# Router logits computed as four column-tiled partial sums in one PSUM bank, then folded and transposed by a matmul with a four-block identity

A Trainium2 kernel in raw Bass, reviewed for correctness before it was run.

## The reference

~~~python
import jax, jax.numpy as jnp
from jax import lax
import numpy as np
D_MODEL = 1024
BATCH = 1
SEQ = 256
DEPTH = 1
DEC_BATCH = 8
DEC_SEQ = 16
PAST_LEN = 128
CHUNK = 64
D_RNN = D_MODEL
N_LRU_BLOCKS = 16
LRU_BLOCK = D_RNN // N_LRU_BLOCKS
CONV_WIDTH = 4
LRU_C = 8.0
MLP_CHUNK = 128
N_MLP_GROUPS = 4
MLP_GROUP_DIM = D_MODEL // 8
D_MLP = N_MLP_GROUPS * MLP_GROUP_DIM
SPLITS = (D_RNN, 2 * D_RNN, 2 * D_RNN + D_MLP, 2 * D_RNN + 2 * D_MLP, 2 * D_RNN + 2 * D_MLP + D_MODEL)
N_IN = 2 * D_RNN + 2 * D_MLP + 2 * D_MODEL
N_EXPERTS = 32
TOP_K = 4
D_EXPERT = D_MODEL
SWIGLU_LIMIT = 7.0
SWIGLU_ALPHA = 1.702
MOE_BLOCK = 128
RMS_EPS = 1e-6
LN_EPS = 1e-5
kernel_name = "hawk_gmlp_moe_streaming_step"
def rms_norm(x, g):
    xf = x.astype(jnp.float32)
    y = xf * lax.rsqrt(jnp.mean(xf * xf, axis=-1, keepdims=True) + RMS_EPS)
    return (y * g.astype(jnp.float32)).astype(x.dtype)
def layer_norm(x, g, b):
    xf = x.astype(jnp.float32)
    mu = jnp.mean(xf, axis=-1, keepdims=True)
    xc = xf - mu
    y = xc * lax.rsqrt(jnp.mean(xc * xc, axis=-1, keepdims=True) + LN_EPS)
    return (y * g.astype(jnp.float32) + b.astype(jnp.float32)).astype(x.dtype)
def causal_conv(xb, buf, conv_w, conv_b):
    S = xb.shape[1]
    xp = jnp.concatenate([buf.astype(xb.dtype), xb], axis=1)
    y = conv_b
    for k in range(CONV_WIDTH):
        y = y + xp[:, k:k + S] * conv_w[k]
    return y, xp[:, -(CONV_WIDTH - 1):]
def rg_lru(xc, h0, start, w_rg, b_rg, w_ig, b_ig, lru_lambda):
    B, S, _ = xc.shape
    xblk = xc.reshape(B, S, N_LRU_BLOCKS, LRU_BLOCK)
    r = jax.nn.sigmoid((jnp.einsum('bshi,hij->bshj', xblk, w_rg).reshape(B, S, D_RNN) + b_rg).astype(jnp.float32))
    i = jax.nn.sigmoid((jnp.einsum('bshi,hij->bshj', xblk, w_ig).reshape(B, S, D_RNN) + b_ig).astype(jnp.float32))
    log_a = -LRU_C * r * jax.nn.softplus(-lru_lambda.astype(jnp.float32))
    a = jnp.exp(log_a)
    mult = jnp.sqrt(jnp.maximum(1.0 - jnp.exp(2.0 * log_a), 0.0))
    pos = start + jnp.arange(S)
    mult = jnp.where((pos == 0)[None, :, None], 1.0, mult)
    bterm = mult * i * xc.astype(jnp.float32)
    bterm = bterm.at[:, 0].add(a[:, 0] * h0.astype(jnp.float32))
    def combine(left, right):
        a1, b1 = left
        a2, b2 = right
        return a1 * a2, a2 * b1 + b2
    _, h = lax.associative_scan(combine, (a, bterm), axis=1)
    return h, h[:, -1]
def chunk_spatial_mix(v, w_s, b_s):
    B, S = v.shape[0], v.shape[1]
    n_chunks = -(-S // MLP_CHUNK)
    pad = n_chunks * MLP_CHUNK - S
    vp = jnp.pad(v, ((0, 0), (0, pad), (0, 0), (0, 0)))
    vp = vp.reshape(B, n_chunks, MLP_CHUNK, N_MLP_GROUPS, MLP_GROUP_DIM)
    mask = jnp.tril(jnp.ones((MLP_CHUNK, MLP_CHUNK), dtype=bool))
    ws = jnp.where(mask[None], w_s, 0)
    out = jnp.einsum('gts,bcsgd->bctgd', ws, vp) + b_s.T[None, None, :, :, None]
    return out.reshape(B, n_chunks * MLP_CHUNK, N_MLP_GROUPS, MLP_GROUP_DIM)[:, :S]
def mixer(xn, conv_buf, h0, start, w_in, conv_w, conv_b, w_rg, b_rg, w_ig, b_ig, lru_lambda,
          ln_v_g, ln_v_b, w_s, b_s, w_proj_a, w_proj_b, w_out):
    B, S, _ = xn.shape
    z = xn @ w_in
    xa, ga, u, v, gate_a, gate_b = jnp.split(z, SPLITS, axis=-1)
    xc, new_buf = causal_conv(xa, conv_buf, conv_w, conv_b)
    h, h_last = rg_lru(xc, h0, start, w_rg, b_rg, w_ig, b_ig, lru_lambda)
    ya = (h * jax.nn.gelu(ga.astype(jnp.float32))).astype(xn.dtype) @ w_proj_a
    u = jax.nn.gelu(u)
    v = layer_norm(jax.nn.gelu(v), ln_v_g, ln_v_b)
    vmix = chunk_spatial_mix(v.reshape(B, S, N_MLP_GROUPS, MLP_GROUP_DIM), w_s, b_s).reshape(B, S, D_MLP)
    yb = (u * vmix) @ w_proj_b
    merged = jax.nn.sigmoid(gate_a) * ya + jax.nn.sigmoid(gate_b) * yb
    return merged @ w_out, new_buf, h_last, v
def moe(x2d, w_router, b_router, w_gate_up, b_gate_up, w_down, b_down):
    T, D = x2d.shape
    n_assign = T * TOP_K
    n_blocks = -(-(n_assign + N_EXPERTS * (MOE_BLOCK - 1)) // MOE_BLOCK)
    n_rows = n_blocks * MOE_BLOCK
    logits = (x2d @ w_router + b_router).astype(jnp.float32)
    top_logits, top_idx = lax.top_k(logits, TOP_K)
    gates = jax.nn.softmax(top_logits, axis=-1)
    flat_e = top_idx.reshape(-1).astype(jnp.int32)
    order = jnp.argsort(flat_e)
    sorted_e = flat_e[order]
    counts = jnp.bincount(flat_e, length=N_EXPERTS)
    padded = (counts + MOE_BLOCK - 1) // MOE_BLOCK * MOE_BLOCK
    grp_start = jnp.cumsum(counts) - counts
    pad_end = jnp.cumsum(padded)
    pad_start = pad_end - padded
    dest = pad_start[sorted_e] + jnp.arange(n_assign) - grp_start[sorted_e]
    row_tok = jnp.full((n_rows,), T, jnp.int32).at[dest].set((order // TOP_K).astype(jnp.int32))
    row_gate = jnp.zeros((n_rows,), jnp.float32).at[dest].set(gates.reshape(-1)[order])
    blk_exp = jnp.minimum(jnp.searchsorted(pad_end, jnp.arange(n_blocks) * MOE_BLOCK, side='right'), N_EXPERTS - 1)
    x_pad = jnp.concatenate([x2d, jnp.zeros((1, D), x2d.dtype)], axis=0)
    def expert_block(args):
        tok, e = args
        hb = x_pad[tok]
        gu = (hb @ w_gate_up[e] + b_gate_up[e]).astype(jnp.float32)
        gate, up = gu[:, :D_EXPERT], gu[:, D_EXPERT:]
        gate = jnp.minimum(gate, SWIGLU_LIMIT)
        up = jnp.clip(up, -SWIGLU_LIMIT, SWIGLU_LIMIT)
        act = (up + 1.0) * (gate * jax.nn.sigmoid(SWIGLU_ALPHA * gate))
        return (act.astype(x2d.dtype) @ w_down[e] + b_down[e]).astype(jnp.float32)
    outs = lax.map(expert_block, (row_tok.reshape(n_blocks, MOE_BLOCK), blk_exp))
    y = jnp.zeros((T + 1, D), jnp.float32).at[row_tok].add(outs.reshape(n_rows, D) * row_gate[:, None])
    return y[:T].astype(x2d.dtype)
def layer(x, conv_buf, h0, start, norm1_g, w_in, conv_w, conv_b, w_rg, b_rg, w_ig, b_ig, lru_lambda,
          ln_v_g, ln_v_b, w_s, b_s, w_proj_a, w_proj_b, w_out, norm2_g, w_router, b_router,
          w_gate_up, b_gate_up, w_down, b_down):
    B, S, D = x.shape
    mix, new_buf, h_last, v_rows = mixer(rms_norm(x, norm1_g), conv_buf, h0, start, w_in, conv_w, conv_b,
                                         w_rg, b_rg, w_ig, b_ig, lru_lambda, ln_v_g, ln_v_b, w_s, b_s,
                                         w_proj_a, w_proj_b, w_out)
    x = x + mix
    x = x + moe(rms_norm(x, norm2_g).reshape(B * S, D), w_router, b_router,
                w_gate_up, b_gate_up, w_down, b_down).reshape(B, S, D)
    return x, new_buf, h_last, v_rows
def setup_inputs(seed: int = 0) -> dict:
    key = jax.random.key(seed)
    ks = iter(jax.random.split(key, 40))
    def nrm(shape, scale):
        return jax.random.normal(next(ks), shape, jnp.float32) * scale
    u_a = jax.random.uniform(next(ks), (DEPTH, D_RNN), jnp.float32, minval=0.9, maxval=0.999)
    return {
        "x_prompt": nrm((BATCH, SEQ, D_MODEL), 1.0),
        "x_sample": nrm((DEC_BATCH, DEC_SEQ, D_MODEL), 1.0),
        "state_conv": nrm((DEPTH, DEC_BATCH, CONV_WIDTH - 1, D_RNN), 1.0),
        "state_h": nrm((DEPTH, DEC_BATCH, D_RNN), 0.5),
        "norm1_g": 1.0 + nrm((DEPTH, D_MODEL), 0.02),
        "w_in": nrm((DEPTH, D_MODEL, N_IN), D_MODEL ** -0.5),
        "conv_w": nrm((DEPTH, CONV_WIDTH, D_RNN), CONV_WIDTH ** -0.5),
        "conv_b": nrm((DEPTH, D_RNN), 0.01),
        "w_rg": nrm((DEPTH, N_LRU_BLOCKS, LRU_BLOCK, LRU_BLOCK), LRU_BLOCK ** -0.5),
        "b_rg": nrm((DEPTH, D_RNN), 0.01),
        "w_ig": nrm((DEPTH, N_LRU_BLOCKS, LRU_BLOCK, LRU_BLOCK), LRU_BLOCK ** -0.5),
        "b_ig": nrm((DEPTH, D_RNN), 0.01),
        "lru_lambda": jnp.log(u_a) - jnp.log1p(-u_a),
        "ln_v_g": 1.0 + nrm((DEPTH, D_MLP), 0.02),
        "ln_v_b": nrm((DEPTH, D_MLP), 0.01),
        "w_s": nrm((DEPTH, N_MLP_GROUPS, MLP_CHUNK, MLP_CHUNK), MLP_CHUNK ** -0.5),
        "b_s": 1.0 + nrm((DEPTH, N_MLP_GROUPS, MLP_CHUNK), 0.1),
        "w_proj_a": nrm((DEPTH, D_RNN, D_MODEL), D_RNN ** -0.5),
        "w_proj_b": nrm((DEPTH, D_MLP, D_MODEL), D_MLP ** -0.5),
        "w_out": nrm((DEPTH, D_MODEL, D_MODEL), D_MODEL ** -0.5),
        "norm2_g": 1.0 + nrm((DEPTH, D_MODEL), 0.02),
        "w_router": nrm((DEPTH, D_MODEL, N_EXPERTS), D_MODEL ** -0.5),
        "b_router": nrm((DEPTH, N_EXPERTS), 0.01),
        "w_gate_up": nrm((DEPTH, N_EXPERTS, D_MODEL, 2 * D_EXPERT), D_MODEL ** -0.5),
        "b_gate_up": nrm((DEPTH, N_EXPERTS, 2 * D_EXPERT), 0.01),
        "w_down": nrm((DEPTH, N_EXPERTS, D_EXPERT, D_MODEL), D_EXPERT ** -0.5),
        "b_down": nrm((DEPTH, N_EXPERTS, D_MODEL), 0.01),
        "final_norm_g": 1.0 + nrm((D_MODEL,), 0.02),
    }
def reference(x_prompt, x_sample, state_conv, state_h, norm1_g, w_in, conv_w, conv_b, w_rg, b_rg,
              w_ig, b_ig, lru_lambda, ln_v_g, ln_v_b, w_s, b_s, w_proj_a, w_proj_b, w_out, norm2_g,
              w_router, b_router, w_gate_up, b_gate_up, w_down, b_down, final_norm_g):
    yp, ys = x_prompt, x_sample
    conv_p, h_p, conv_s, h_s, v_s = [], [], [], [], []
    for l in range(DEPTH):
        lp = (norm1_g[l], w_in[l], conv_w[l], conv_b[l], w_rg[l], b_rg[l], w_ig[l], b_ig[l], lru_lambda[l],
              ln_v_g[l], ln_v_b[l], w_s[l], b_s[l], w_proj_a[l], w_proj_b[l], w_out[l], norm2_g[l],
              w_router[l], b_router[l], w_gate_up[l], b_gate_up[l], w_down[l], b_down[l])
        nb = yp.shape[0]
        yp, buf_p, hl_p, _ = layer(yp, jnp.zeros((nb, CONV_WIDTH - 1, D_RNN), yp.dtype),
                                   jnp.zeros((nb, D_RNN), jnp.float32), 0, *lp)
        conv_p.append(buf_p)
        h_p.append(hl_p)
        ys, buf_s, hl_s, v_rows = layer(ys, state_conv[l], state_h[l], PAST_LEN, *lp)
        conv_s.append(buf_s)
        h_s.append(hl_s)
        v_s.append(v_rows)
    y_prompt = rms_norm(yp, final_norm_g)
    y_sample = rms_norm(ys, final_norm_g)
    return (y_prompt, y_sample, jnp.stack(conv_p), jnp.stack(h_p), jnp.stack(conv_s), jnp.stack(h_s), jnp.stack(v_s))
_drawn_inputs = setup_inputs
def setup_inputs(seed=0):
    import zlib
    import numpy as np
    out = dict(_drawn_inputs(seed))
    spreads = {}
    factors = {'b_rg': 23.801,
     'b_ig': 15.854,
     'ln_v_g': 2.831,
     'ln_v_b': 4.607,
     'b_gate_up': 8.0,
     'b_down': 8.0,
     'final_norm_g': 9.685}
    for name, (base, spread) in spreads.items():
        noise = np.random.default_rng([zlib.crc32(name.encode()), seed]).standard_normal(out[name].shape)
        drawn = base * np.exp(spread * noise) if base else spread * noise
        out[name] = __import__('jax').numpy.asarray(drawn.astype(out[name].dtype))
    for name, factor in factors.items():
        out[name] = (out[name] * factor).astype(out[name].dtype)
    return out
~~~

## The kernel before

This version passed the check below.

Parts that the change does not touch are left out, as marked.

~~~python
from contextlib import ExitStack
import concourse.bass as bass
from concourse import mybir
ALU = mybir.AluOpType
ACT = mybir.ActivationFunctionType
F32 = mybir.dt.float32
F32R = mybir.dt.float32r
BF16 = mybir.dt.bfloat16
I32 = mybir.dt.int32
U32 = mybir.dt.uint32
AX_X = mybir.AxisListType.X
P = 128
D = 1024
CB = D // P
SEQ = 256
ST, SF = 8, 16
T = SEQ + ST * SF
TT = T // P
CW = 4
PADP = CW - 1 + SEQ
PADS = CW - 1 + SF
DM = 512
MG = DM // P
NE = 32
TOPK = 4
LIMIT, ALPHA = 7.0, 1.702
RMS_EPS, LN_EPS = 1e-6, 1e-5
KB = 4
UC = 512
MIX_RING = 2
RAW_RING = 4
MIX_SPLIT = 3
SPLIT_RING = 4
IN_CHUNKS = [5, 0, 1, 2, 3, 4, 6, 7, 8, 9]
NZ = len(IN_CHUNKS) - 1
Z_U = 2
PB_U = Z_U + 2 * NZ
PA_U = PB_U + 2
WO_U = PA_U + 4
MIX_U = WO_U + 4
EXP_U = 12
COMBINE_BANKS = ((2, 2), (1, 0), (0, 6))
GATHER_BANKS = (0, 2, 6, 0)
FAR = 1000.0
G1_R, CBIAS_R, BRG_R, BIG_R, LAM_R, CONVW_R = 0, 8, 16, 24, 32, 40
ROWS = CONVW_R + CW * CB
# ... lines 47 to 51 left out
):
    base = (nc.sbuf_base + 31) // 32 * 32
    with ExitStack() as ctx:
        def at(name, offset, shape, dt=F32):
            return nc.alloc_sbuf_tensor_at(name, shape, dt, offset=base + offset)
        def sem(name):
            return ctx.enter_context(nc.semaphore(name))
# ... lines 59 to 98 left out
        pick_t = at("pick_t", 169984, [P, 2, T], F32R)
        wr = at("wr", 173056, [P, CB, NE])
        sel = at("sel", 174080, [2 * NE, P], F32R)
        post = at("post", 174592, [NE, T], F32R)
        xpad = at("xpad", 176128, [P, CB, PADP + ST * PADS])
        yb_h = at("yb_h", 176128, [P, MG, T], F32R)
        yb_l = at("yb_l", 182272, [P, MG, T], F32R)
        bias_raw = at("bias_raw", 176128, [2 * NE, 2 * D])
        xnt = at("xnt", 176128, [P, CB, T])
        u = at("u", 189440, [P, MG, T])
        v = at("v", 195584, [P, TT, DM])
        y = at("y", 189440, [P, TT, D])
        lruw = at("lruw", 201728, [P, 2, CB, P])
        n2b = at("n2b", 201728, [P, D])
        fnb = at("fnb", 65536, [P, D])
        rows = at("rows", 209920, [ROWS, P])
        ident = at("ident", 210432, [P, P])
        iota_s = at("iota_s", 209920, [P, P])
        cols = at("cols", 210944, [P, ROWS])
        tri = at("tri", 211232, [P, P], BF16)
        small = at("small", 211488, [P, 320])
        pos = at("pos", 100352, [P, TT, NE])
        gat = at("gat", 100736, [P, TT, NE])
        h0 = small[:, 0:64].rearrange("p (c b) -> p c b", b=ST)
        st8 = small[:, 64:128]
        pack = at("pack", 100352, [P, CB, 36])
        ones_b = at("ones_b", 101504, [P, P], BF16)
        onehot = at("onehot", 101760, [2 * NE, NE])
        cnt_i = at("cnt_i", 101888, [1, 1], I32)
        slot_p = at("slot_p", 101920, [P, 1])
        pos_e = at("pos_e", 102112, [P, TT, 2])
        gslot = at("gslot", 101952, [P, 1])
        brb = at("brb", 101984, [P, NE])
        lg = at("lg", 126976, [P, TT, NE])
        mx = at("mx", 127360, [P, TT, 8])
        ix = at("ix", 127456, [P, TT, 8], U32)
        ixf = at("ixf", 127552, [P, TT, 8])
        ex = at("ex", 127648, [P, TT, 8])
        oh = at("oh", 127744, [P, TT, TOPK, NE])
        mask = at("mask", 129280, [P, TT, NE], BF16)
        maskf = at("maskf", 129472, [P, TT, NE])
        gat_t = at("gat_t", 129856, [3 * NE, T], F32R)
        gat3 = at("gat3", 131424, [P, TT, 3, NE])
        cnt = at("cnt", 131392, [1, 8])
        xn2 = at("xn2", 139264, [P, TT, D])
        squares = at("squares", 184320, [P, D])
        squares3 = at("squares3", 143360, [P, D])
        lam8 = small[:, 128:152]
        bn = small[:, 152:170].rearrange("p (t k) -> p t k", k=6)
        bnm = small[:, 170:176].rearrange("p (t k) -> p t k", k=2)
        rt = small[:, 192:256]
        ps = ctx.enter_context(nc.psum_tensor("ps", [P, 8, 512], F32))
        x_loaded, rows_loaded = [sem(f"x_loaded{t}") for t in range(TT)], sem("rows_loaded")
        lruw_loaded, ws_loaded, ln_loaded = sem("lruw_loaded"), sem("ws_loaded"), sem("ln_loaded")
        late_loaded, y_loaded, bias_loaded = sem("late_loaded"), sem("y_loaded"), sem("bias_loaded")
        fnb_loaded = sem("fnb_loaded")
        mix_landed = [sem(f"mix_landed{i}") for i in range(MIX_RING)]
        exp_landed = [sem(f"exp_landed{i}") for i in range(RAW_RING)]
        high_done, low_done, unit_used = sem("high_done"), sem("low_done"), sem("unit_used")
        const_ready, pool_step, dve_step = sem("const_ready"), sem("pool_step"), sem("dve_step")
        zeroed = sem("zeroed")
        squared, rstd_in, rstd_out, xs_ready = sem("squared"), sem("rstd_in"), sem("rstd_out"), sem("xs_ready")
        rows_turned, rows_copied, xs_turned, xn_high, xn_ready = (
            sem("rows_turned"), sem("rows_copied"), sem("xs_turned"), sem("xn_high"), sem("xn_ready"))
        lam_in, lam_exp, lam_ln_in, lam_ln, lam_ready = (
            sem("lam_in"), sem("lam_exp"), sem("lam_ln_in"), sem("lam_ln"), sem("lam_ready"))
        z_ready, z_evac, conv_done = sem("z_ready"), sem("z_evac"), sem("conv_done")
        gates_mm, gates_read, decay_ready, mult_in, mult_ready, lru_ready, scanned = (
            sem("gates_mm"), sem("gates_read"), sem("decay_ready"), sem("mult_in"), sem("mult_ready"),
            sem("lru_ready"), sem("scanned"))
        vmix_read = sem("vmix_read")
        v_mm, v_read, ln_in, ln_out, v_ready = sem("v_mm"), sem("v_read"), sem("ln_in"), sem("ln_out"), sem("v_ready")
        ws_turned, ws_ready, vmix_mm, yb_ready = sem("ws_turned"), sem("ws_ready"), sem("vmix_mm"), sem("yb_ready")
        pb_mm, pb_read, pa_mm, mrg_ready, wo_mm, y_ready = (
            sem("pb_mm"), sem("pb_read"), sem("pa_mm"), sem("mrg_ready"), sem("wo_mm"), sem("y_ready"))
        st_packed, st_turned, st_ready = sem("st_packed"), sem("st_turned"), sem("st_ready")
        sq2, r2_in, r2_out, xn2_ready, xn2_turned, xnt_ready, xn2_high = (
            sem("sq2"), sem("r2_in"), sem("r2_out"), sem("xn2_ready"), sem("xn2_turned"), sem("xnt_ready"),
            sem("xn2_high"))
        logits_mm, top_ready, top_exp, mask_ready, pos_mm, pos_ready, post_mm, route_ready = (
            sem("logits_mm"), sem("top_ready"), sem("top_exp"), sem("mask_ready"), sem("pos_mm"),
            sem("pos_ready"), sem("post_mm"), sem("route_ready"))
        zeros_ready = sem("zeros_ready")
        gat_ready, bd_mm = sem("gat_ready"), sem("bd_mm")
        ranks_ready, column_ready = sem("ranks_ready"), sem("column_ready")
        ranks_seen, column_seen = sem("ranks_seen"), sem("column_seen")
        pick_ready, pick_used, sel_ready, sel_used = (
            sem("pick_ready"), sem("pick_used"), sem("sel_ready"), sem("sel_used"))
        gathered, xt_ready, xt_low_ready, out_high, out_ready, pick_t_ready, combined, y_added = (
            sem("gathered"), sem("xt_ready"), sem("xt_low_ready"), sem("out_high"), sem("out_ready"), sem("pick_t_ready"),
            sem("combined"), sem("y_added"))
        clipped, up_clipped, silu_done, act_ready, act_turned, at_high, at_ready, gslot_ready = (
            sem("clipped"), sem("up_clipped"), sem("silu_done"), sem("act_ready"), sem("act_turned"), sem("at_high"),
            sem("at_ready"), sem("gslot_ready"))
        xn2_low, r3_mean = sem("xn2_low"), sem("r3_mean")
        sq3, r3_in, r3_out, out_final, stored = sem("sq3"), sem("r3_in"), sem("r3_out"), sem("out_final"), sem("stored")
        def halves(w):
            return w.rearrange("o (h j p) n -> (o h) p j n", j=KB, p=P)
        win, wpa, wpb, wout = halves(w_in), halves(w_proj_a), halves(w_proj_b), halves(w_out)
        wgu = w_gate_up.rearrange("o e (h j p) n -> (o e) h p j n", j=KB, p=P)
        wdn = w_down.rearrange("o e (h j p) n -> (o e) h p j n", j=KB, p=P)
        def mix_unit(n):
            if n < PB_U:
                c = IN_CHUNKS[n // 2]
                return win[n % 2][:, :, c * UC:(c + 1) * UC]
            if n < PA_U:
                c = n - PB_U
# ... lines 206 to 208 left out
        def exp_unit(e, m):
# ... lines 210 to 212 left out
            else:
                c, half, w = m % 2, (m - 8) // 2, wdn
            return w[bass.ds(e, 1), half, :, :, c * UC:(c + 1) * UC].rearrange("o p j n -> (o p) j n")
        def wait_part(eng, ready, parts, k, i, unit):
            if i < parts - 1:
# ... lines 218 to 223 left out
        def _(sp):
# ... lines 225 to 266 left out
            sp.wait_ge(low_done, rounds * (NE * EXP_U) + MIX_U)
            sp.dma_start(fnb[:], final_norm_g.rearrange("(o d) -> o d", o=1).broadcast_to([P, D])).then_inc(fnb_loaded, 16)
            sp.wait_ge(out_final, TT)
            sp.dma_start(y_prompt.rearrange("o (t p) d -> p (o t) d", p=P), y[:, 0:2, :]).then_inc(stored, 16)
# ... lines 271 to 273 left out
        def _(pool):
# ... lines 275 to 279 left out
            link(pool.memset(ident[:], 0.0))
            pool.affine_select(out=ident[:], in_=ident[:], compare_op=ALU.not_equal, fill=1.0, base=0,
                               pattern=[[-1, P]], channel_multiplier=1).then_inc(const_ready, 1)
            pool.memset(lruw[:], 0.0).then_inc(zeroed, 1)
            pool.memset(ws_raw[:, 1], 0.0).then_inc(zeroed, 1)
            pool.memset(xpad[:, :, 0:CW - 1], 0.0).then_inc(const_ready, 1)
            pool.wait_ge(zeroed, 2)
            pool.dma_start(ws_raw[:, 0], w_s.rearrange("o g t s -> t (o g) s")).then_inc(ws_loaded, 16)
            for b in range(ST):
                pool.dma_start(ws_raw[b * SF:(b + 1) * SF, 1, :, b * SF:(b + 1) * SF],
                               w_s[:, :, 0:SF, 0:SF].rearrange("o g t s -> t (o g) s")).then_inc(ws_loaded, 16)
            for k, w in enumerate((w_rg, w_ig)):
                for q in range(2):
                    pool.dma_start(lruw[64 * q:64 * q + 64, k, :, 64 * q:64 * q + 64],
                                   w.rearrange("o (c q) i j -> q i (o c) j", q=2)[q]).then_inc(lruw_loaded, 16)
            pool.dma_start(lng[:], ln_v_g.broadcast_to([P, DM])).then_inc(ln_loaded, 16)
            pool.dma_start(lnb[:], ln_v_b.broadcast_to([P, DM])).then_inc(ln_loaded, 16)
            pool.dma_start(bsb[:], b_s.broadcast_to([P, MG, P])).then_inc(ln_loaded, 16)
            link(pool.memset(tri[:], 1.0))
            link(pool.affine_select(out=tri[:], in_=tri[:], compare_op=ALU.is_gt, fill=0.0, base=0,
                                    pattern=[[1, P]], channel_multiplier=-1))
            link(pool.memset(ones_b[:], 1.0))
            for k in range(2):
                pool.wait_ge(ws_ready, k + 1)
                pool.affine_select(out=wst[:, k], in_=wst[:, k], compare_op=ALU.is_ge, fill=0.0, base=0,
                                   pattern=[[0, MG], [1, P]], channel_multiplier=-1).then_inc(const_ready, 1)
            pool.wait_ge(rows_copied, 1)
            link(pool.iota(iota_s[:], pattern=[[1, P]], base=0, channel_multiplier=0, allow_small_or_imprecise_dtypes=True))
            link(pool.iota(slot_p[:], pattern=[[0, 1]], base=0, channel_multiplier=1, allow_small_or_imprecise_dtypes=True))
            link(pool.memset(onehot[:], 0.0))
            link(pool.affine_select(out=onehot[:], in_=onehot[:], compare_op=ALU.not_equal, fill=1.0, base=0,
                                    pattern=[[-1, NE]], channel_multiplier=1))
            pool.affine_select(out=onehot[:], in_=onehot[:], compare_op=ALU.not_equal, fill=1.0, base=-NE,
                               pattern=[[-1, NE]], channel_multiplier=1).then_inc(const_ready, 1)
            pool.dma_start(brb[:], b_router.broadcast_to([P, NE])).then_inc(late_loaded, 16)
            pool.wait_ge(gates_mm, 4)
            pool.dma_start(n2b[:], norm2_g.broadcast_to([P, D])).then_inc(late_loaded, 16)
            pool.wait_ge(unit_used, PA_U)
            for k in range(2):
                pool.dma_start(bias_raw[k * NE:(k + 1) * NE, :], b_gate_up.rearrange("o e n -> (o e) n")).then_inc(bias_loaded, 16)
            pool.wait_ge(mrg_ready, CB)
            pool.dma_start(wr[:], w_router.rearrange("o (c p) e -> p (o c) e", p=P)).then_inc(late_loaded, 16)
            for k in range(3):
                pool.dma_start(bdn[k * NE:(k + 1) * NE, :], b_down.rearrange("o e n -> (o e) n")).then_inc(late_loaded, 16)
            pool.wait_ge(gat_ready, 1)
            pool.wait_ge(const_ready, 5)
            def next_ranks(r):
                pool.wait_ge(sel_used, r * NE + 1)
                pool.sem_inc(ranks_seen, 1)
                pool.tensor_scalar(pos[:], pos[:], -float(P), None, ALU.add)
                pool.tensor_scalar(post[:], post[:].bitcast(F32), -float(P), None, ALU.add).then_inc(ranks_ready, 1)
                pool.wait_ge(ranks_ready, r)
                pool.sem_inc(ranks_seen, 1)
            def pair(p_, g):
                pool.wait_ge(pick_used, p_ * 2 + 1)
                pool.tensor_copy(pos_e[:], pos[:, :, bass.ds(g * 2, 2)]).then_inc(column_ready, 1)
                pool.wait_ge(column_ready, p_ + 1)
                pool.sem_inc(column_seen, 1)
                for t in range(TT):
                    for x in range(2):
                        i_ = pool.tensor_scalar(pick[:, t, x, :], iota_s[:], pos_e[:, t, x:x + 1], None, ALU.is_equal)
                i_.then_inc(pick_ready, 1)
                for x in range(2):
                    pool.wait_ge(sel_used, p_ * 2 + (x + 1))
                    pool.tensor_copy(sel[:], onehot[:, bass.ds(g * 2 + x, 1)].broadcast_to([2 * NE, P])).then_inc(sel_ready, 1)
            with pool.Fori(0, NE // 2) as g:
                pair(g, g)
            rounds = pool.value_load(cnt_i[0:1, 0:1], min_val=1, max_val=TT)
            with pool.Fori(1, TT) as r:
                with pool.If(r < rounds):
                    next_ranks(r)
                    with pool.Fori(0, NE // 2) as g:
                        pair(r * (NE // 2) + g, g)
                pool.nop()
        @block.scalar
        def _(act):
            def high(n):
                act.wait_ge(mix_landed[n % MIX_RING], 16 * (n // MIX_RING + 1))
                if n >= MIX_SPLIT:
                    act.wait_ge(unit_used, n - MIX_SPLIT + 1)
                act.activation(split_h[:, n % MIX_SPLIT], raw[:, n % MIX_RING], ACT.Copy).then_inc(high_done, 1)
            act.preload_act_table(ACT.Sqrt)
            for t in range(TT):
                act.wait_ge(x_loaded[t], 16)
                act.activation(xs[:, t, :], x_in[:, t, :], ACT.Square, accum_out=st8[:, t:t + 1]).then_inc(squared, 1)
            act.wait_ge(rstd_in, 1)
            act.activation(st8[:, 8:8 + TT], st8[:, 4:4 + TT], ACT.Sqrt).then_inc(rstd_out, 1)
            high(0)
# ... lines 368 to 425 left out
                    decays(c - 5)
            for n in range(PB_U + 3, MIX_U):
                high(n)
            act.preload_act_table(ACT.Sqrt)
            for k in range(2):
                for t in range(TT):
                    n = TT * k + t
                    act.wait_ge(y_ready, n + 1)
                    if n >= 2:
                        act.wait_ge(sq2, n - 1)
                    act.activation(squares[:, UC * (n % 2):UC * (n % 2) + UC], y[:, t, UC * k:UC * k + UC], ACT.Square,
                                   accum_out=rt[:, 48 + n:49 + n]).then_inc(sq2, 1)
            act.wait_ge(r2_in, 1)
            act.activation(rt[:, 8:8 + TT], rt[:, 4:4 + TT], ACT.Sqrt).then_inc(r2_out, 1)
            act.preload_act_table(ACT.Exp)
            for t in range(TT):
                act.wait_ge(xn2_ready, t + 1)
                act.activation(xn_h[:, t, :], xn2[:, t, :], ACT.Copy).then_inc(xn2_high, 1)
            for t in range(TT):
                for half in range(2):
                    act.wait_ge(xn2_turned, 2 * t + half + 1)
                    act.activation(xnt[:, 4 * half:4 * half + 4, t * P:(t + 1) * P],
                                   ps[:, 2 * t + half, :].rearrange("p (c t) -> p c t", t=P), ACT.Copy).then_inc(xnt_ready, 1)
            act.wait_ge(top_ready, 1)
            for t in range(TT):
                i_ = act.activation(ex[:, t, 0:TOPK], mx[:, t, 0:TOPK], ACT.Exp, bias=rt[:, 16 + t:17 + t], accum_out=rt[:, 20 + t:21 + t])
            i_.then_inc(top_exp, 1)
            act.preload_act_table(ACT.Silu)
            act.activation(gslot[:], slot_p[:], ACT.Copy, scale=0.0).then_inc(gslot_ready, 1)
            def out_high_part(it, x):
                act.wait_ge(zeros_ready, 1)
                act.wait_ge(unit_used, it * EXP_U + MIX_U)
                act.wait_ge(gslot_ready, it + 1)
                act.activation(out_h[x][:], ps[:, 4:6, :].rearrange("p a b -> p (a b)"), ACT.Copy, scale=gslot[:, 0:1]).then_inc(out_high, 1)
            def expert(p_, x):
                it = p_ * 2 + x
                def high(m):
                    act.wait_ge(exp_landed[m % RAW_RING], it * (16 * EXP_U // RAW_RING) + 16 * (m // RAW_RING + 1))
                    act.wait_ge(unit_used, it * EXP_U + (MIX_U + m - SPLIT_RING + 1))
                    act.activation(split_h[:, m % SPLIT_RING], raw[:, m % RAW_RING], ACT.Copy).then_inc(high_done, 1)
                def silu(j):
                    act.wait_ge(clipped, it * 2 + (j + 1))
                    act.activation(sil[:], g1[:], ACT.Silu, scale=ALPHA).then_inc(silu_done, 1)
                def turned_high(j):
                    act.wait_ge(act_turned, it * 2 + (j + 1))
                    act.activation(at_h[:, 4 * j:4 * j + 4, :].rearrange("p c s -> p (c s)"), ps[:, 6 + j, :], ACT.Copy).then_inc(at_high, 1)
                for m in range(3):
                    high(m)
                if x == 0:
                    for k in range(2):
                        act.wait_ge(gathered, p_ * 4 + (k + 1))
                        act.activation(xt_h[:, 4 * k:4 * k + 4].rearrange("p c x s -> p (c x s)"),
                                       ps[:, 2 * k:2 * k + 2, :].rearrange("p a b -> p (a b)"), ACT.Copy).then_inc(xt_ready, 1)
                    high(3)
                out_high_part(it, 1 - x)
# ... lines 481 to 491 left out
                act.wait_ge(pick_used, it + 2)
                act.activation(gslot[:], ps[:, 3, 0:1], ACT.Copy, scale=1.0 / ALPHA).then_inc(gslot_ready, 1)
            with act.Fori(0, NE // 2) as g:
                for x in range(2):
# ... lines 496 to 513 left out
        def _(dve):
# ... lines 515 to 619 left out
            dve.wait_ge(ln_loaded, 48)
            link(dve.tensor_tensor(v[:], v[:], lng[:].unsqueeze(1).broadcast_to([P, TT, DM]), ALU.mult))
            dve.tensor_tensor(v[:], v[:], lnb[:].unsqueeze(1).broadcast_to([P, TT, DM]), ALU.add).then_inc(v_ready, 1)
            def gate_mix():
                for g in range(MG):
                    dve.wait_ge(vmix_mm, g + 1)
                    s_p = tmp[:, g, :]
                    dve.tensor_tensor(s_p[:, 0:SEQ].rearrange("p (n t) -> p n t", t=P), ps[:, 4 + g, 0:SEQ].rearrange("p (n t) -> p n t", t=P),
                                      bsb[:, g, :].unsqueeze(1).broadcast_to([P, 2, P]), ALU.add)
                    i_ = dve.tensor_tensor(s_p[:, SEQ:T].rearrange("p (b s) -> p b s", s=SF), ps[:, 4 + g, SEQ:T].rearrange("p (b s) -> p b s", s=SF),
                                           bsb[:, g, 0:SF].unsqueeze(1).broadcast_to([P, ST, SF]), ALU.add)
                i_.then_inc(vmix_read, 1)
                dve.wait_ge(vmix_read, 1)
                link(dve.tensor_tensor(u[:], tmp[:], u[:], ALU.mult))
            for c in range(NZ):
# ... lines 635 to 642 left out
                if c == 2:
                    dve.wait_ge(z_evac, 4 + 8)
                    dve.wait_ge(const_ready, 2)
                    conv(0)
                if c == 3:
# ... lines 648 to 683 left out
                    dve.tensor_tensor(y[:, t, UC * k:UC * k + UC], y[:, t, UC * k:UC * k + UC], ps[:, 4 * (1 - k) + t, :],
                                      ALU.add).then_inc(y_ready, 1)
                if k == 0:
                    for q in range(2):
                        dve.wait_ge(st_turned, q + 1)
                        i_ = dve.tensor_copy(state_out[:, 512 * q:512 * q + 512], ps[0:36, 4 * q + 3, :])
                    i_.then_inc(st_ready, 1)
                    dve.wait_ge(late_loaded, 6 * 16)
                    link(dve.tensor_copy(bdn_hl[:], bdn[:]))
                    link(dve.tensor_tensor(bdn_hl[NE:2 * NE, :], bdn[NE:2 * NE, :], bdn_hl[NE:2 * NE, :].bitcast(F32), ALU.subtract))
            dve.wait_ge(sq2, 2 * TT)
            link(dve.tensor_tensor(rt[:, 0:TT], rt[:, 48:48 + TT], rt[:, 48 + TT:48 + 2 * TT], ALU.add))
            link(dve.tensor_scalar(rt[:, 4:4 + TT], rt[:, 0:TT], 1.0 / D, RMS_EPS, ALU.mult, ALU.add))
            dve.reciprocal(rt[:, 4:4 + TT], rt[:, 4:4 + TT]).then_inc(r2_in, 1)
            dve.wait_ge(r2_out, 1)
            for t in range(TT):
                dve.scalar_tensor_tensor(out=xn2[:, t, :], in0=y[:, t, :], scalar=rt[:, 8 + t:9 + t], in1=n2b[:],
                                         op0=ALU.mult, op1=ALU.mult).then_inc(xn2_ready, 1)
            for t in range(TT):
                dve.wait_ge(xn2_high, t + 1)
                i_ = dve.tensor_tensor(xn_l[:, t, :], xn2[:, t, :], xn_h[:, t, :].bitcast(F32), ALU.subtract)
            i_.then_inc(xn2_low, 1)
            dve.wait_ge(logits_mm, 1)
            link(dve.tensor_tensor(lg[:], ps[:, 6, 0:TT * NE].rearrange("p (t e) -> p t e", e=NE),
                                   brb[:].unsqueeze(1).broadcast_to([P, TT, NE]), ALU.add))
            for t in range(TT):
                i_ = dve.max(mx[:, t, :], lg[:, t, :])
            link(i_)
            dve.tensor_scalar(rt[:, 16:16 + TT], mx[:, :, 0], -1.0, None, ALU.mult).then_inc(top_ready, 1)
            for t in range(TT):
                i_ = dve.max_index(ix[:, t, :], mx[:, t, :], lg[:, t, :])
            link(i_)
            link(dve.tensor_copy(ixf[:], ix[:]))
            for t in range(TT):
                i_ = dve.tensor_tensor(oh[:, t], iota_s[:, 0:NE].unsqueeze(1).broadcast_to([P, TOPK, NE]),
                                       ixf[:, t, 0:TOPK].unsqueeze(2).broadcast_to([P, TOPK, NE]), ALU.is_equal)
            link(i_)
            link(dve.tensor_reduce(maskf[:], oh[:].rearrange("p t k e -> p t e k"), AX_X, ALU.add))
            dve.tensor_copy(mask[:], maskf[:]).then_inc(mask_ready, 1)
            dve.wait_ge(top_exp, 1)
            link(dve.reciprocal(rt[:, 24:24 + TT], rt[:, 20:20 + TT]))
            link(dve.tensor_tensor(ex[:, :, 0:TOPK], ex[:, :, 0:TOPK], rt[:, 24:24 + TT].unsqueeze(2).broadcast_to([P, TT, TOPK]), ALU.mult))
            link(dve.tensor_tensor(oh[:], oh[:], ex[:, :, 0:TOPK].unsqueeze(3).broadcast_to([P, TT, TOPK, NE]), ALU.mult))
            link(dve.tensor_reduce(gat[:], oh[:].rearrange("p t k e -> p t e k"), AX_X, ALU.add))
            link(dve.tensor_copy(gat3[:], gat[:].unsqueeze(2).broadcast_to([P, TT, 3, NE])))
            link(dve.tensor_scalar(maskf[:], maskf[:], FAR, -FAR, ALU.mult, ALU.add))
            dve.wait_ge(pos_mm, 1)
# ... lines 731 to 835 left out
        def _(pe):
            def three(out, a_h, a_l, b_h, b_l, start, stop):
                pe.matmul(out, a_h, b_h, start=start, stop=False)
                pe.matmul(out, a_h, b_l, start=False, stop=False)
                return pe.matmul(out, a_l, b_h, start=False, stop=stop)
            pe.wait_ge(const_ready, 1)
            pe.wait_ge(rows_loaded, 8 * 16)
            pe.transpose(ps[:, 0, 0:ROWS], rows[:], ident[0:ROWS, 0:ROWS])
# ... lines 844 to 898 left out
            def lru_gates(hf):
                for k in range(2):
# ... lines 901 to 906 left out
                    for b in range(4):
                        i_ = pe.matmul(ps[:, 4 * (1 - k) + b, 0:T], lruw[:, k, 4 * hf + b, :], xc[:, 4 * hf + b, :], start=True, stop=True)
                    i_.then_inc(gates_mm, 1)
            pe.wait_ge(conv_done, 1)
            pe.wait_ge(lruw_loaded, 64)
            lru_gates(0)
            pe.wait_ge(v_ready, 1)
            pe.wait_ge(const_ready, 4)
            pe.wait_ge(gates_read, 1)
            for g in range(MG):
                for t in range(TT):
                    i_ = pe.matmul(ps[:, 4 + g, t * P:(t + 1) * P], v[:, t, g * P:(g + 1) * P], wst[:, t // 2, g, :], start=True, stop=True)
                i_.then_inc(vmix_mm, 1)
            z_chunk(6, 0, 12 + Z_U, lambda b: pe.wait_ge(gates_read, 2))
# ... lines 921 to 924 left out
            for k in range(2):
                pe.wait_ge(low_done, PB_U + k + 1)
                pe.wait_ge(z_evac, 4 * (9 + k))
                channel_unit((PB_U + k) % MIX_SPLIT, 0, 4 * (1 - k), (yb_h, yb_l), True, True, pb_mm)
            for k in range(2):
                for h in range(2):
# ... lines 931 to 940 left out
                    for t in range(TT):
                        for j in range(KB):
                            ts_ = slice(t * P, (t + 1) * P)
                            i_ = three(ps[:, 4 * (1 - k) + t, :], mrg_h[:, KB * h + j, ts_], mrg_l[:, KB * h + j, ts_],
                                       split_h[:, n % MIX_SPLIT, j, :], split_l[:, n % MIX_SPLIT, j, :],
                                       h == 0 and j == 0, h == 1 and j == KB - 1)
                        if t == TT - 1:
                            i_.then_inc(unit_used, 1)
                        elif h:
                            i_.then_inc(wo_mm, 1)
                if k == 0:
                    pe.wait_ge(st_packed, 2)
                    for c in range(CB):
                        i_ = pe.transpose(ps[0:36, 4 * (c // 4) + 3, (c % 4) * P:(c % 4 + 1) * P], pack[:, c, :], ident[:])
                        if c % 4 == 3:
                            i_.then_inc(st_turned, 1)
            pe.wait_ge(y_ready, 2 * TT)
            for t in range(TT):
                pe.wait_ge(xn2_ready, t + 1)
                for c in range(CB):
                    i_ = pe.transpose(ps[:, 2 * t + c // 4, (c % 4) * P:(c % 4 + 1) * P], xn2[:, t, c * P:(c + 1) * P], ident[:])
                    if c % 4 == 3:
                        i_.then_inc(xn2_turned, 1)
            for t in range(TT):
                pe.wait_ge(xnt_ready, 2 * (t + 1))
                for c in range(CB):
                    i_ = pe.matmul(ps[:, 6, t * NE:(t + 1) * NE], xnt[:, c, t * P:(t + 1) * P], wr[:, c, :], start=c == 0, stop=c == CB - 1)
            i_.then_inc(logits_mm, 1)
            pe.wait_ge(mask_ready, 1)
            pe.wait_ge(st_ready, 1)
            for t in range(TT):
                for s_ in range(t + 1):
                    pe.matmul(ps[:, 7, t * NE:(t + 1) * NE], tri[:] if s_ == t else ones_b[:], mask[:, s_, :], start=s_ == 0, stop=s_ == t)
            for t in range(TT):
                i_ = pe.matmul(ps[:, 7, TT * NE:(TT + 1) * NE], ones_b[:], mask[:, t, :], start=t == 0, stop=t == TT - 1)
            i_.then_inc(pos_mm, 1)
            pe.wait_ge(pos_ready, 1)
            for t in range(TT):
                j_ = pe.transpose(ps[0:NE, 5, t * P:(t + 1) * P], pos[:, t, :], ident[:])
                if t < 2:
                    j_.then_inc((pick_used, sel_used)[t], 1)
                i_ = pe.transpose(ps[0:3 * NE, 4, t * P:(t + 1) * P], gat3[:, t].rearrange("p k e -> p (k e)"), ident[:])
            i_.then_inc(post_mm, 1)
            pe.wait_ge(gat_ready, 1)
            for t in range(TT):
                for k in range(2):
                    i_ = pe.matmul(ps[:, 2 * t + k, :], gat_t[:, t * P:(t + 1) * P], bdn_hl[:, UC * k:UC * k + UC], start=True, stop=True)
                i_.then_inc(bd_mm, 1)
            pe.wait_ge(route_ready, 1)
            pe.wait_ge(pick_t_ready, 1)
            pe.wait_ge(xn2_high, TT)
            pe.wait_ge(xn2_low, 1)
            pe.matmul(ps[:, 4, :], pick_t[:, 1, 0:P], xn_h[:, 0, 0:UC], start=True, stop=True)
            pe.matmul(ps[:, 5, :], pick_t[:, 1, 0:P], xn_h[:, 0, 0:UC], start=True, stop=True).then_inc(zeros_ready, 1)
            def combine(t, bank, x, start, stop):
                for k in range(2):
# ... lines 997 to 1014 left out
            def expert(p_, x, e):
# ... lines 1016 to 1025 left out
                def linear(m, bank, bias_col):
                    if x == 0 and m == 0:
                        pe.wait_ge(xt_ready, p_ * 2 + 2)
                    pe.matmul(ps[:, bank, :], sel[:], bias_hl[:, bias_col:bias_col + UC], start=True, stop=False)
                    if x == 0 and m == 0:
                        pe.wait_ge(xt_low_ready, p_ * 2 + 1)
                    unit(m, bank, xt_h[:, :, x], xt_l[:, :, x], False, False)
                    if x == 0 and m == 0:
                        pe.wait_ge(xt_low_ready, p_ * 2 + 2)
                    unit(m + 1, bank, xt_h[:, :, x], xt_l[:, :, x], False, True)
                def turn(j):
                    pe.wait_ge(act_ready, it * 2 + (j + 1))
# ... lines 1038 to 1042 left out
                else:
# ... lines 1044 to 1046 left out
                    for t, bank in COMBINE_BANKS[::-1]:
                        combine(t, bank, 1, True, False)
                    pe.wait_ge(out_ready, p_ * 2 + 2)
                    for t, bank in COMBINE_BANKS:
                        combine(t, bank, 0, False, True).then_inc(combined, 1)
                    pe.wait_ge(y_added, p_ * TT + 1)
                pe.wait_ge(sel_ready, it + 1)
                linear(0, 2, 0)
                linear(2, 3, D)
# ... lines 1056 to 1061 left out
                linear(6, 1, D + UC)
                pe.matmul(ps[:, 2, 0:T], sel[0:NE, :], post[:], start=True, stop=True).then_inc(sel_used, 1)
                for t in range(TT):
                    i_ = pe.matmul(ps[:, 3, 0:1], pick[:, t, x, :].bitcast(F32), gat[:, t, bass.ds(e, 1)], start=t == 0, stop=t == TT - 1)
                i_.then_inc(pick_used, 1)
                pe.wait_ge(at_ready, it * 2 + 1)
                unit(8, 4, at_h, at_l, True, False)
                unit(9, 5, at_h, at_l, True, False, lambda: turn(1))
                pe.wait_ge(at_ready, it * 2 + 2)
                unit(10, 4, at_h, at_l, False, True)
                unit(11, 5, at_h, at_l, False, True)
            with pe.Fori(0, NE // 2) as g:
                for x in range(2):
# ... lines 1075 to 1085 left out
            for t, bank in COMBINE_BANKS:
                combine(t, bank, 1, True, True).then_inc(combined, 1)
_INS = ['x_prompt', 'x_sample', 'state_conv', 'state_h', 'norm1_g', 'w_in', 'conv_w', 'conv_b', 'w_rg', 'b_rg',
        'w_ig', 'b_ig', 'lru_lambda', 'ln_v_g', 'ln_v_b', 'w_s', 'b_s', 'w_proj_a', 'w_proj_b', 'w_out', 'norm2_g',
        'w_router', 'b_router', 'w_gate_up', 'b_gate_up', 'w_down', 'b_down', 'final_norm_g']
_OUTS = [((1, SEQ, D), 'float32'), ((ST, SF, D), 'float32'), ((1, 1, CW - 1, D), 'float32'), ((1, 1, D), 'float32'),
         ((1, ST, CW - 1, D), 'float32'), ((1, ST, D), 'float32'), ((1, ST, SF, DM), 'float32')]
def kernel(**inputs):
# ... lines 1094 to 1099 left out
    for name in _INS:
        a = _np.ascontiguousarray(inputs[name])
        arrays[f"in_{name}_dram"] = a
        args.append(nc.dram_tensor(f"in_{name}_dram", a.shape, _mybir.dt.from_np(a.dtype), kind="ExternalInput").ap())
    for i, (shape, dtype) in enumerate(_OUTS):
        dt = _mybir.dt.from_np(_np.dtype(dtype))
        args.append(nc.dram_tensor(f"out_{i}_dram", shape, dt, kind="ExternalOutput").ap())
# ... lines 1107 to 1110 left out
~~~

## The change

The router product becomes eight wide matmuls instead of twenty-four narrow ones. `wr[:, c, :]` is the stationary operand, `xnt[:, c, :]` streams all 384 tokens, and the eight contraction chunks are spread over the four 32-partition quadrants of bank 6. The scalar engine copies the four partial sums to `logits_q`. One matmul per token tile against `onehot`, now four stacked 32x32 identities, then adds the quarters and returns the logits with tokens on partitions, in bank 7.

~~~diff
--- before.py
+++ after.py
@@ -122,14 +122,15 @@
         h0 = small[:, 0:64].rearrange("p (c b) -> p c b", b=ST)
         st8 = small[:, 64:128]
         pack = at("pack", 100352, [P, CB, 36])
         ones_b = at("ones_b", 101504, [P, P], BF16)
-        onehot = at("onehot", 101760, [2 * NE, NE])
+        onehot = at("onehot", 101760, [P, NE])
         cnt_i = at("cnt_i", 101888, [1, 1], I32)
         slot_p = at("slot_p", 101920, [P, 1])
         pos_e = at("pos_e", 102112, [P, TT, 2])
         gslot = at("gslot", 101952, [P, 1])
         brb = at("brb", 101984, [P, NE])
+        logits_q = at("logits_q", 133120, [P, T])
         lg = at("lg", 126976, [P, TT, NE])
         mx = at("mx", 127360, [P, TT, 8])
         ix = at("ix", 127456, [P, TT, 8], U32)
         ixf = at("ixf", 127552, [P, TT, 8])
@@ -178,8 +179,9 @@
         logits_mm, top_ready, top_exp, mask_ready, pos_mm, pos_ready, post_mm, route_ready = (
             sem("logits_mm"), sem("top_ready"), sem("top_exp"), sem("mask_ready"), sem("pos_mm"),
             sem("pos_ready"), sem("post_mm"), sem("route_ready"))
         zeros_ready = sem("zeros_ready")
+        quarters_mm, quarters_ready = sem("quarters_mm"), sem("quarters_ready")
         gat_ready, bd_mm = sem("gat_ready"), sem("bd_mm")
         ranks_ready, column_ready = sem("ranks_ready"), sem("column_ready")
         ranks_seen, column_seen = sem("ranks_seen"), sem("column_seen")
         pick_ready, pick_used, sel_ready, sel_used = (
@@ -308,9 +310,13 @@
             link(pool.iota(slot_p[:], pattern=[[0, 1]], base=0, channel_multiplier=1, allow_small_or_imprecise_dtypes=True))
             link(pool.memset(onehot[:], 0.0))
             link(pool.affine_select(out=onehot[:], in_=onehot[:], compare_op=ALU.not_equal, fill=1.0, base=0,
                                     pattern=[[-1, NE]], channel_multiplier=1))
-            pool.affine_select(out=onehot[:], in_=onehot[:], compare_op=ALU.not_equal, fill=1.0, base=-NE,
+            link(pool.affine_select(out=onehot[:], in_=onehot[:], compare_op=ALU.not_equal, fill=1.0, base=-NE,
+                                    pattern=[[-1, NE]], channel_multiplier=1))
+            link(pool.affine_select(out=onehot[:], in_=onehot[:], compare_op=ALU.not_equal, fill=1.0, base=-2 * NE,
+                                    pattern=[[-1, NE]], channel_multiplier=1))
+            pool.affine_select(out=onehot[:], in_=onehot[:], compare_op=ALU.not_equal, fill=1.0, base=-3 * NE,
                                pattern=[[-1, NE]], channel_multiplier=1).then_inc(const_ready, 1)
             pool.dma_start(brb[:], b_router.broadcast_to([P, NE])).then_inc(late_loaded, 16)
             pool.wait_ge(gates_mm, 4)
             pool.dma_start(n2b[:], norm2_g.broadcast_to([P, D])).then_inc(late_loaded, 16)
@@ -340,9 +346,9 @@
                         i_ = pool.tensor_scalar(pick[:, t, x, :], iota_s[:], pos_e[:, t, x:x + 1], None, ALU.is_equal)
                 i_.then_inc(pick_ready, 1)
                 for x in range(2):
                     pool.wait_ge(sel_used, p_ * 2 + (x + 1))
-                    pool.tensor_copy(sel[:], onehot[:, bass.ds(g * 2 + x, 1)].broadcast_to([2 * NE, P])).then_inc(sel_ready, 1)
+                    pool.tensor_copy(sel[:], onehot[0:2 * NE, bass.ds(g * 2 + x, 1)].broadcast_to([2 * NE, P])).then_inc(sel_ready, 1)
             with pool.Fori(0, NE // 2) as g:
                 pair(g, g)
             rounds = pool.value_load(cnt_i[0:1, 0:1], min_val=1, max_val=TT)
             with pool.Fori(1, TT) as r:
@@ -445,8 +451,10 @@
                 for half in range(2):
                     act.wait_ge(xn2_turned, 2 * t + half + 1)
                     act.activation(xnt[:, 4 * half:4 * half + 4, t * P:(t + 1) * P],
                                    ps[:, 2 * t + half, :].rearrange("p (c t) -> p c t", t=P), ACT.Copy).then_inc(xnt_ready, 1)
+            act.wait_ge(quarters_mm, 1)
+            act.activation(logits_q[:], ps[:, 6, 0:T], ACT.Copy).then_inc(quarters_ready, 1)
             act.wait_ge(top_ready, 1)
             for t in range(TT):
                 i_ = act.activation(ex[:, t, 0:TOPK], mx[:, t, 0:TOPK], ACT.Exp, bias=rt[:, 16 + t:17 + t], accum_out=rt[:, 20 + t:21 + t])
             i_.then_inc(top_exp, 1)
@@ -703,9 +711,9 @@
                 dve.wait_ge(xn2_high, t + 1)
                 i_ = dve.tensor_tensor(xn_l[:, t, :], xn2[:, t, :], xn_h[:, t, :].bitcast(F32), ALU.subtract)
             i_.then_inc(xn2_low, 1)
             dve.wait_ge(logits_mm, 1)
-            link(dve.tensor_tensor(lg[:], ps[:, 6, 0:TT * NE].rearrange("p (t e) -> p t e", e=NE),
+            link(dve.tensor_tensor(lg[:], ps[:, 7, 0:TT * NE].rearrange("p (t e) -> p t e", e=NE),
                                    brb[:].unsqueeze(1).broadcast_to([P, TT, NE]), ALU.add))
             for t in range(TT):
                 i_ = dve.max(mx[:, t, :], lg[:, t, :])
             link(i_)
@@ -960,12 +968,17 @@
                 for c in range(CB):
                     i_ = pe.transpose(ps[:, 2 * t + c // 4, (c % 4) * P:(c % 4 + 1) * P], xn2[:, t, c * P:(c + 1) * P], ident[:])
                     if c % 4 == 3:
                         i_.then_inc(xn2_turned, 1)
-            for t in range(TT):
-                pe.wait_ge(xnt_ready, 2 * (t + 1))
-                for c in range(CB):
-                    i_ = pe.matmul(ps[:, 6, t * NE:(t + 1) * NE], xnt[:, c, t * P:(t + 1) * P], wr[:, c, :], start=c == 0, stop=c == CB - 1)
+            pe.wait_ge(xnt_ready, 2 * TT)
+            for c in range(CB):
+                q = NE * (c % 4)
+                i_ = pe.matmul(ps[q:q + NE, 6, 0:T], wr[:, c, :], xnt[:, c, :], start=c < 4, stop=c >= 4)
+            i_.then_inc(quarters_mm, 1)
+            pe.wait_ge(quarters_ready, 1)
+            pe.wait_ge(const_ready, 5)
+            for t in range(TT):
+                i_ = pe.matmul(ps[:, 7, t * NE:(t + 1) * NE], logits_q[:, t * P:(t + 1) * P], onehot[:], start=True, stop=True)
             i_.then_inc(logits_mm, 1)
             pe.wait_ge(mask_ready, 1)
             pe.wait_ge(st_ready, 1)
             for t in range(TT):
~~~

## The check

The check is the build for the chip, then a run in the instruction-level simulator with its race detector on. The run must end, and the outputs must be finite and agree with the reference within bounds. The ways it can end:

A. it passes
B. a data race: two accesses to the same memory (SBUF, PSUM or DRAM) that nothing orders, a PSUM bank conflict among them
C. a semaphore race: a wait that different increments can meet, or an increment or clear that is not ordered with a wait and can change what the wait sees
D. deadlock or hang: instructions wait on each other for ever, whether the build finds the cycle, the simulator stops, or the run times out
E. NaN or inf turns up in an output or on the way
F. wrong values: finite, but they differ from the reference by more than the check allows
G. a read of memory that was never written or still holds another tile's data, or an access out of bounds
H. the build refuses the kernel: no space, an operand or instruction that the hardware rules do not allow, or a check of the builder such as low-precision accumulation
I. the chip stops the program with an error

## The review, before the run

**Partial sums in bank 6.** `q = NE * (c % 4)` gives 0, 32, 64, 96, then the same again. `start=c < 4, stop=c >= 4` opens each quadrant once and closes it on its second chunk. The Trainium skill, "PSUM — Partial Sum Buffer", puts the region cleared by a starting matmul at one bank by the quadrants it writes. Opening the group at 32 therefore leaves the bits of the group at 0 alone, and c=4..7 add. The output is 384 fp32 columns, 1536 bytes, inside one bank. All 128 partitions of columns 0:384 are written before the copy reads them.

**Legality of the column tiles.** No tile position is passed, so it must follow from the output's start partition. Nothing else visible in this kernel writes a matmul at a nonzero PSUM partition. The skill's "TensorE: Matmul & The Clock Gate" lists 0/32/64/96 as start partitions and reports a 4x4 packing. It also carries a remark about an unsupported quadrant 3 in a bus-selection table. The operands are plain fp32 (`wr`, `xnt`). A builder rule against start partition 96 is the main refusal risk.

**Earlier users of bank 6.** The k=0 half of w_out used banks 4, 5, 6. `pe.wait_ge(y_ready, 2 * TT)` proves that the vector engine has read them. The `xn2` transposes use only banks 0 to 5. After the quarters, PE waits `quarters_ready` before going on, so later users of bank 6 follow the scalar read.

**Bank 7 before `st_ready`.** The logits now enter bank 7 ahead of `pe.wait_ge(st_ready, 1)`, and the state transposes left `ps[0:36, 7]` for the vector engine to copy. That copy sits in the k == 0 branch, ahead of the three k=1 `y_ready` increments on the same in-order engine, so `y_ready` 6 implies it is done. The parent already reused bank 3 for `xn2` transposes under the same argument. The position matmuls overwrite bank 7 only after `mask_ready`, which follows the `lg` read.

**Counts.** `xnt_ready` gets 2 per tile, 6 in all, and PE waits 6. `quarters_mm`, `quarters_ready` and `logits_mm` each get one increment and one waited value of 1. `const_ready` gets identity, `xpad`, two `wst` and `onehot`, five in all, every one from Pool. The new wait for 5 names the last of them.

**Progress.** The scalar engine issues all six `xnt` copies before waiting on `quarters_mm`. Pool's path to `onehot` needs only `ws_ready` and `rows_copied`, both far upstream. No cycle.

**`onehot`.** `base + p - e` is zero at p = e, e+32, e+64 and e+96, so the four selects give four stacked identities. The extra in-place selects are each wrapped in `link`, and the last carries `const_ready`. It remains 128 bytes per partition, ending exactly at `cnt_i`. The copy into `sel` is cut to `onehot[0:2 * NE, ...]`, so its shape still matches.

**Fold.** `logits_q[:, t * P:(t + 1) * P]` transposed times `onehot` is [128 tokens, 32], the sum of four quarters. Each t starts and stops its own columns, so nothing accumulates across them. `lg` now reads bank 7.

**Numerics.** The products stay fp32 and only the order of addition changes. A shift near 1e-6 is small against likely gaps between fourth and fifth logits over 384 tokens.

**`logits_q` placement.** It covers 133120..134656. Visible neighbours end at 132576 (`gat3`) and resume at 139264 (`xn2`). The offsets of `bdn_hl` and `state_out` are not shown, and each could be alive now: one until `bd_mm`, the other until its store drains. Either one there would be overwritten. A 12288-byte `xn_h` or `xn_l` cannot fit in that gap beside a live `xn2`.

**Least trust:** the matmul at `ps[q:q + NE, 6, 0:T]` for q = 96, then the offset 133120. No visible line shows a fault in either.

A 0.73, B 0.05, C 0.01, D 0.02, E 0.01, F 0.04, G 0.02, H 0.11, I 0.01

Forecast: A

## The result

The version passed the check. It also gave the right result on a Trainium2 chip.

## An earlier try

An earlier version of this change failed with a data race:

~~~text
RaceCondition: Single-core race (core 0)
READ(onehot_116) without proper synchronization with prior op WRITE(onehot_116) which is Pool instruction #38, but this READ is only synchronized with Pool instructions through #37.
Prior Instruction I-731 :  PL TensorScalarAffineSelect out=[dt.float32@onehot_116_set:[[32, 128], [1, 32]]] in=[R[Pool_val_1065353216_732], dt.float32@onehot_116_set:[[32, 128], [1, 32]]] base=-96 pattern=[[-1, 32]] channel_multiplier=1 compare_op=AluOpType.not_equal fill_value=nan  update:S[const_ready]++1
Current Instruction I-3874 :  PE Matmult wait:S[quarters_ready]>=1 out=[dt.float32@ps_set+3584:[[4096, 128], [1, 32]]] in=[dt.float32@onehot_116_set:[[32, 128], [1, 32]], dt.float32@logits_q_122_set:[[384, 128], [1, 128]]] start_tensor_calc=True stop_tensor_calc=True tile_size=(128, 128) tile_position=(0, 0) 
~~~

From that version to this one:

~~~diff
--- before.py
+++ after.py
@@ -969,18 +969,19 @@
                     i_ = pe.transpose(ps[:, 2 * t + c // 4, (c % 4) * P:(c % 4 + 1) * P], xn2[:, t, c * P:(c + 1) * P], ident[:])
                     if c % 4 == 3:
                         i_.then_inc(xn2_turned, 1)
             pe.wait_ge(xnt_ready, 2 * TT)
             for c in range(CB):
                 q = NE * (c % 4)
                 i_ = pe.matmul(ps[q:q + NE, 6, 0:T], wr[:, c, :], xnt[:, c, :], start=c < 4, stop=c >= 4)
             i_.then_inc(quarters_mm, 1)
             pe.wait_ge(quarters_ready, 1)
+            pe.wait_ge(const_ready, 5)
             for t in range(TT):
                 i_ = pe.matmul(ps[:, 7, t * NE:(t + 1) * NE], logits_q[:, t * P:(t + 1) * P], onehot[:], start=True, stop=True)
             i_.then_inc(logits_mm, 1)
             pe.wait_ge(mask_ready, 1)
             pe.wait_ge(st_ready, 1)
             for t in range(TT):
                 for s_ in range(t + 1):
                     pe.matmul(ps[:, 7, t * NE:(t + 1) * NE], tri[:] if s_ == t else ones_b[:], mask[:, s_, :], start=s_ == 0, stop=s_ == t)
             for t in range(TT):
~~~

## Which parts matter

Each of these was run through the same check:

- the change without its part at lines 344 to 344 (from `pool.tensor_copy(sel[:], onehot[:, bass.ds(g * 2 + x, 1)].broadcast_to`) of the kernel before: was refused by the build ("ValueError: Cannot broadcast partition dimension for SBTensorHandle or PSumTensorHandle /   line 1120, in kernel: hawk_gmlp_moe_streaming_step(nc, *args) /   line 275, in hawk_gmlp_moe_streaming_step: @block.gpsimd")
- the change without its part at lines 707 to 967 (from `link(dve.tensor_tensor(lg[:], ps[:, 6, 0:TT * NE].rearrange("p (t e) -`) of the kernel before: deadlocked ("DeadlockException: Deadlock detected! / simulate(): machine quiescent with 44 timeline(s) still parked — deadlock: /   core 0 I-1155: parked on SemWait { wait: SyncWait { sync_type: semaphore, id: 183, ant_name: Some("quarters_mm"), wait_mode: sem_ge_imm, wait_value: Some(1), wait_reg: None }, receive_overhead_ns: 8 }")

## Why

**`onehot` read by the tensor engine.** This is the place that an earlier try decides. Before the change Pool was the only visible reader of `onehot`, in the copies to `sel`, after its own `pool.wait_ge(const_ready, 5)`. The fold matmul makes PE a reader too, and earlier than that: Pool's wait stands after `pool.wait_ge(gat_ready, 1)`, which comes after the logits.

The earlier try waited only on `quarters_ready`, which the scalar engine raises and which says nothing of Pool's last select. The detector refused the read: "this READ is only synchronized with Pool instructions through #37", while the select with `base=-96` and `update:S[const_ready]++1` is #38. Adding `pe.wait_ge(const_ready, 5)` cured it. The visible increments are the identity, `xpad`, two for `wst`, and the last `onehot` select, so 5 names that select. PE's earlier `pe.wait_ge(const_ready, 4)` stops at the second `wst` select. How PE came to be ordered through #37 is not shown; the body of `link` is among the lines left out.

**The four partial sums in bank 6.** `q = NE * (c % 4)` visits 0, 32, 64 and 96 twice, and `start=c < 4` opens each quadrant once. The Trainium skill, "PSUM — Partial Sum Buffer", says a starting matmul clears the written bits, not the data, of one bank over the quadrants it writes, so the four groups can stand open together. With `start=c == 0` three quadrants would have no opening clear and could add onto old data (not run). All 128 partitions of columns 0:384 are written, so no unwritten lane is multiplied by the zeros in `onehot`.

**Bank 6 handed over.** PE raises `quarters_mm` on its last quarter. The scalar copy waits for it, and PE does not go on before `pe.wait_ge(quarters_ready, 1)`. In the run without the PE and vector parts, the scalar engine reached `act.wait_ge(quarters_mm, 1)` after its `xnt` copies, and no instruction was left to raise that semaphore. It parked there. This shows that the parts must come together, nothing about their order.

**Bank 7 taken early.** The logits now land there before `pe.wait_ge(st_ready, 1)`. The vector engine's copy of `ps[0:36, 4 * q + 3, :]` stands in its `k == 0` branch, before the three `y_ready` increments of k=1. PE has already passed `pe.wait_ge(y_ready, 2 * TT)`, which is 6. The position matmuls overwrite bank 7 only after `mask_ready`, which follows the read into `lg`.

**Shape of `sel`.** With `onehot` grown to 128 partitions, the copy needs `onehot[0:2 * NE, ...]`. Without that slice the build stops with "Cannot broadcast partition dimension".

**What stays open.** No run varied the start flags, the quadrant at 96 or the offset 133120 of `logits_q`. Neighbours in the left-out lines cannot be checked from the text; the passing run speaks for them only as a whole. Nor is the margin by which the reordered sums keep the same top four printed.

## On a chip

This version also gave the right result on a Trainium2 chip, so the matmul into partitions 96 to 127 and the four open groups worked there for these inputs. A simulator pass alone would have left open the silicon's own behaviour of the PSUM written bits, which by the Trainium skill ("PSUM — Partial Sum Buffer") persist from one kernel to the next and raise no error when misused. The opening matmul in each quadrant removes that dependence; this rests on the skill page and the code.

## The review in hindsight

The forecast was right. The step that carries most, in view of the earlier try, is the count: "`const_ready` gets identity, `xpad`, two `wst` and `onehot`, five in all, every one from Pool. The new wait for 5 names the last of them." That wait is exactly what the racing version lacked.

The review did not say what would happen without it, and put its least trust in q = 96 and offset 133120, where no run shows a fault. The more fragile point was that `onehot` had gained a reader on another engine. It could be found by listing every reader of `onehot` and the wait in front of each.

The bank 7 argument, with `y_ready` 6 implying that the state copy is done, was worked out from code order, and the race detector raised nothing there. The check that the `sel` copy "is cut to `onehot[0:2 * NE, ...]`, so its shape still matches" is borne out by the build's refusal when that part is left out.

One gap is small: for the placement of `onehot` it compared only the bytes per partition. Partitions 64 to 127 are newly written, and whether anything earlier still needed them there was not asked. The run found no conflict.

## What to carry to other kernels

When a constant gets a reader on another engine, give that engine its own wait for the constant's last write. A wait that the old reader performs, or a wait on a third engine's semaphore, may cover the writer only up to an earlier instruction. When a constant is widened, recheck every old use of its whole shape. For several accumulation groups open in one PSUM bank, each with its own opening matmul, check that each quadrant has exactly one opening matmul and that the groups share no quadrant.
